# A change to a kernel

A Trainium2 kernel in raw Bass. Each change is traced through the code before it is run; then its result is given, and at the end why.

## The inputs

From the reference program:

~~~python
D_MODEL = 1024
BATCH = 1
SEQ = 512
DEPTH = 1
SSM_HEADS = 16
SSM_HEAD_DIM = 64
SSM_WIDTH = SSM_HEADS * SSM_HEAD_DIM
SSM_GROUPS = 2
SSM_STATE = 128
CONV_WIDTH = 4
CHUNK = 128
CONV_DIM = SSM_WIDTH + 2 * SSM_GROUPS * SSM_STATE
ATT_HEADS = 16
ATT_HEAD_DIM = 64
ATT_WIDTH = ATT_HEADS * ATT_HEAD_DIM
Q_BLOCK = 128
MIX_WIDTH = SSM_WIDTH + ATT_WIDTH
D_FF = 4 * D_MODEL
SPLITS = [SSM_WIDTH,
          SSM_WIDTH + CONV_DIM,
          SSM_WIDTH + CONV_DIM + SSM_HEADS,
          SSM_WIDTH + CONV_DIM + SSM_HEADS + ATT_WIDTH,
          SSM_WIDTH + CONV_DIM + SSM_HEADS + 2 * ATT_WIDTH,
          SSM_WIDTH + CONV_DIM + SSM_HEADS + 3 * ATT_WIDTH]
IN_COLS = SPLITS[-1] + ATT_HEADS
DEEPNORM_ALPHA = (2.0 * DEPTH) ** 0.25
DEEPNORM_BETA = (8.0 * DEPTH) ** -0.25
LN_EPS = 1e-5
RMS_EPS = 1e-5
HEAD_DIM = 64
N_Q_HEADS = 8
N_KV_HEADS = 2
Q_REP = N_Q_HEADS // N_KV_HEADS
ATTN_WIDTH = N_Q_HEADS * HEAD_DIM
KV_WIDTH = N_KV_HEADS * HEAD_DIM
WINDOW = 128
def setup_inputs(seed=0):
    out = dict(first_inputs(seed))
    for name, value in second_inputs(seed + 1).items():
        if name != "x":
            out[name + "_2"] = value
    return out
def setup_inputs(seed=0):
    import zlib
    import numpy as np
    out = dict(_drawn_inputs(seed))
    spreads = {}
    factors = {'conv_b': 6.241,
     'ln1_b': 2.981,
     'ln2_b': 3.117,
     'b_in_2': 3.012,
     'sinks_2': 50.595,
     'ln_v_g_2': 5.92,
     'ln_v_b_2': 25.869,
     'b_spatial_2': 4.199,
     'b_router_2': 3.664,
     'b_gate_2': 8.0,
     'b_up_2': 8.0,
     'b_down_2': 6.376,
     'ln2_b_2': 2.851,
     'b_out_2': 2.905}
    for name, (base, spread) in spreads.items():
        noise = np.random.default_rng([zlib.crc32(name.encode()), seed]).standard_normal(out[name].shape)
        drawn = base * np.exp(spread * noise) if base else spread * noise
        out[name] = __import__('jax').numpy.asarray(drawn.astype(out[name].dtype))
    for name, factor in factors.items():
        out[name] = (out[name] * factor).astype(out[name].dtype)
    return out
~~~

## The kernel

This version passes the check below. Parts that the changes do not touch are left out, as marked.

~~~python
from contextlib import ExitStack
import concourse.bass as bass
from concourse import mybir
F32 = mybir.dt.float32
BF16 = mybir.dt.bfloat16
I32 = mybir.dt.int32
U32 = mybir.dt.uint32
ALU = mybir.AluOpType
ACT = mybir.ActivationFunctionType
AX_X = mybir.AxisListType.X
P = 128
D = 1024
S = 512
T = S // P
KB = D // P
HALF = 512
# ... lines 17 to 27 left out
ALPHA = 2.0 ** 0.25
EPS = 1e-5
NEG = -1e30
EXPERTS = 32
# ... lines 32 to 35 left out
TOP_K = 4
CAP = 64
MAX_SLOTS = S * TOP_K // CAP + EXPERTS - 1
LIST = MAX_SLOTS + 1
# ... lines 40 to 46 left out
def plan_weights(A):
# ... lines 48 to 52 left out
    gates = 0
# ... lines 54 to 77 left out
class Weights:
    def __init__(self, nc, ctx, A):
# ... lines 80 to 82 left out
        self.landed = [ctx.enter_context(nc.semaphore(f"weights_landed{i}")) for i in range(RING)]
# ... lines 84 to 123 left out
    def step(ins):
        count[0] += 1
        ins.then_inc(sem, 1)
        eng.wait_ge(sem, count[0])
    return step
def bc_mid(ap, n):
    return ap.unsqueeze(1).to_broadcast([ap.shape[0], n, ap.shape[-1]])
def bc_last(ap, n):
    return ap.unsqueeze(2).to_broadcast([ap.shape[0], ap.shape[-1], n])
# ... lines 133 to 135 left out
def stage_prepare(nc, A, G):
    with ExitStack() as ctx:
        def sb(name, shape, dt=F32):
            return ctx.enter_context(nc.sbuf_tensor(name, shape, dt))
        sem = G.sem
# ... lines 141 to 152 left out
        ps = G.ps
# ... lines 154 to 283 left out
def stage_streams(nc, A, G):
    with ExitStack() as ctx:
        def sb(name, shape, dt=F32):
            return ctx.enter_context(nc.sbuf_tensor(name, shape, dt))
        sem = G.sem
        ps = G.ps
# ... lines 290 to 301 left out
        gates = sb("gate_rows", [P, 2, HALF])
# ... lines 303 to 523 left out
def stage_mixer(nc, A, G):
# ... lines 525 to 528 left out
    with ExitStack() as ctx:
        def sb(name, shape, dt=F32):
            return ctx.enter_context(nc.sbuf_tensor(name, shape, dt))
        sem = G.sem
        ps = G.ps
        B_PROJ, B_LOG, B_TR, B_X, B_Y, B_PV = 0, 2, 4, 5, 6, 7
# ... lines 535 to 881 left out
        def sem(x):
            return G.sem(f"{name}_{x}")
        self.nc, self.G, self.gain, self.shift = nc, G, gain, shift
        self.u_ok, self.var_ok, self.root_ok = sem("u_ok"), sem("var_ok"), sem("root_ok")
        self.normed, self.step, self.gain_in = sem("normed"), sem("step"), sem("gain_in")
# ... lines 887 to 895 left out
        nc, X = self.nc, self.G.X
# ... lines 897 to 907 left out
        nc, X = self.nc, self.G.X
# ... lines 909 to 913 left out
        nc, X = self.nc, self.G.X
# ... lines 915 to 920 left out
def stage_out(nc, A, G):
    with ExitStack() as ctx:
        def sb(name, shape, dt=F32):
            return ctx.enter_context(nc.sbuf_tensor(name, shape, dt))
        sem = G.sem
        ps = G.ps
# ... lines 927 to 929 left out
        sq_ok, added, ss_done, ss_read, rt_ok, r_ok, scaled = (sem(x) for x in (
# ... lines 931 to 967 left out
        def _(pe):
# ... lines 969 to 985 left out
            def turn_x(t):
                pe.wait_ge(ln.ready, t + 1)
                for k in range(KB):
                    m = nc.tensor.transpose(ps[:, TURN[t][k // 4], (k % 4) * P:(k % 4 + 1) * P], G.X[:, t, k * P:(k + 1) * P],
                                            G.ident[:])
                m.then_inc(turned, 1)
# ... lines 992 to 1060 left out
class SevenProducts:
# ... lines 1062 to 1069 left out
    def product(self, f, name, j):
        return 14 * f + 2 * self.ORDER.index(name) + j + 1
# ... lines 1072 to 1094 left out
def stage_ffn(nc, A, G):
    with ExitStack() as ctx:
        def sb(name, shape, dt=F32):
            return ctx.enter_context(nc.sbuf_tensor(name, shape, dt))
        sem = G.sem
        ps = G.ps
# ... lines 1101 to 1170 left out
        def _(pe):
# ... lines 1172 to 1221 left out
            def turn_x(t):
                pe.wait_ge(ln.ready, t + 1)
                if t >= 2:
                    pe.wait_ge(h_ok, 2 * (t - 1))
                for k in range(KB):
                    m = nc.tensor.transpose(ps[:, 2 * (t % 2) + k // 4, (k % 4) * P:(k % 4 + 1) * P],
                                            G.X[:, t, k * P:(k + 1) * P], G.ident[:])
                m.then_inc(turned, 1)
# ... lines 1230 to 1253 left out
        def _(dve):
# ... lines 1255 to 1298 left out
            def down(g):
                f = 2 * g + 1
                y = lambda name: y_operand(f, name)
                def keep(*names):
                    for name in names if g else ():
                        for j in range(2):
                            rows = kept(name)[:, j, :]
                            dve.wait_ge(seven.done, seven.product(f, name, j))
                            seven.wait_kept(dve, g - 1, name, j)
                            nc.vector.tensor_tensor(rows, rows, bank(f, name, j), ALU.add).then_inc(seven.kept_dve, 1)
                for h in range(2):
                    G.W.wait(dve, ("down", g, h))
                seven.t_first(dve, f, y)
                keep("P1", "P2")
                seven.t_second(dve, f, y)
                keep("P3", "P7", "P6", "P5", "P4")
# ... lines 1315 to 1362 left out
def stage_second(nc, A, G):
    NB = 2 * T
    with ExitStack() as ctx:
        def sb(name, shape, dt=F32):
            return ctx.enter_context(nc.sbuf_tensor(name, shape, dt))
        sem = G.sem
        ps = G.ps
# ... lines 1370 to 1417 left out
        def _(pool):
# ... lines 1419 to 1427 left out
            for n in range(NB):
# ... lines 1429 to 1433 left out
                if n == NB - 2:
                    pool.wait_ge(q["gn_mid"], 1)
                    for i, op in ((0, ALU.mult), (1, ALU.add)):
                        nc.gpsimd.tensor_tensor(g[:], g[:], bc_mid(lnr[:, i, :], T), op).then_inc(q["gn_ok"], 1)
                        pool.wait_ge(q["gn_ok"], i + 1)
        @block.scalar
        def _(act):
# ... lines 1441 to 1444 left out
            for n in range(NB):
# ... lines 1446 to 1452 left out
                x.then_inc(q["exp_ok"], 1)
# ... lines 1454 to 1469 left out
            for b in range(2):
                act.wait_ge(q["sgT_done"], 2 * b + 2)
                nc.scalar.copy(mixT[:, 4 + 2 * b + 1, :], ps[:, 4 + 2 * b + 1, :]).then_inc(q["sgT_ok"], 1)
# ... lines 1473 to 1486 left out
        def _(pe):
# ... lines 1488 to 1523 left out
            def logits(n):
                blk, kv = n // 2, n % 2
                if n:
                    pe.wait_ge(q["exp_ok"], n)
# ... lines 1528 to 1549 left out
            def values(n):
# ... lines 1551 to 1554 left out
                for h in range(4):
                    out = ps[HEAD * (h % 2):HEAD * (h % 2) + HEAD, 6, (h // 2) * P:(h // 2 + 1) * P]
                    first = 0 if blk else 1
# ... lines 1558 to 1561 left out
            def spatial_turned():
# ... lines 1563 to 1565 left out
                nc.tensor.transpose(ps[:, 7, 0:8], bsp_rows[:], G.ident[0:8, 0:8]).then_inc(q["wt_done"], 1)
# ... lines 1567 to 1569 left out
            def spatial_gate():
# ... lines 1571 to 1573 left out
                pe.wait_ge(q["exp_ok"], NB)
# ... lines 1575 to 1609 left out
            def turn_x(t):
                pe.wait_ge(ln.ready, t + 1)
                if t:
                    pe.wait_ge(q["h_ok"], 2 * t)
                for k in range(KB):
                    m = nc.tensor.transpose(ps[:, 4 + k // 4, (k % 4) * P:(k % 4 + 1) * P], G.X[:, t, k * P:(k + 1) * P],
                                            G.ident[:])
                m.then_inc(q["turned"], 1)
# ... lines 1618 to 1639 left out
        def _(dve):
# ... lines 1641 to 1679 left out
            def inverse(n):
                dve.wait_ge(q["esink_ok"], n + 1)
                dve.wait_ge(q["exp_ok"], n + 1)
                sm(nc.vector.tensor_tensor(st[:, 4, :], st[:, 2, :], st[:, 3, :], ALU.add))
                nc.vector.reciprocal(st[:, 5, :], st[:, 4, :]).then_inc(q["rinv_ok"], 1)
# ... lines 1685 to 1687 left out
            def spatial_weights():
                dve.wait_ge(q["wt_done"], 1)
                for h in range(2):
                    nc.vector.tensor_tensor(wspT[:, 4 * h:4 * h + 4, :], ps[:, 4 + h, :].rearrange("p (g n) -> p g n", n=P),
                                            bc_mid(G.tri[:], 4), ALU.mult).then_inc(q["wt_ok"], 1)
                nc.vector.tensor_copy(bsp[:], ps[:, 7, 0:8]).then_inc(q["wt_ok"], 1)
            def gate_mean():
                dve.wait_ge(q["gelu_ok"], T)
                nc.vector.tensor_reduce(gs[:, 0, :], g3, AX_X, ALU.add).then_inc(q["gn_mid2"], 1)
# ... lines 1697 to 1704 left out
            def gate_scaled():
                dve.wait_ge(q["groot_ok"], 1)
                step(nc.vector.reciprocal(gs[:, 3, :], gs[:, 2, :]))
                nc.vector.tensor_tensor(g3, g3, bc_last(gs[:, 3, :], HEAD), ALU.mult).then_inc(q["gn_mid"], 1)
            sm = chain(dve, q["sm_step"])
            for n in range(NB):
# ... lines 1711 to 1721 left out
                first = 0 if n // 2 else 1
# ... lines 1723 to 1745 left out
            def finish(t):
# ... lines 1747 to 1754 left out
                nc.vector.tensor_scalar(mv[:, t, 2:3], mv[:, t, 1:2], EPS, None, ALU.add).then_inc(ln.var_ok, 1)
                nc.vector.scalar_tensor_tensor(out=x, in0=x, scalar=mv[:, t, 0:1], in1=ln.gb[:, 0, :], op0=ALU.subtract,
                                               op1=ALU.mult).then_inc(ln.normed, 1)
                dve.wait_ge(ln.root_ok, t + 1)
# ... lines 1759 to 1773 left out
            dve.wait_ge(ln.gain_in, 32)
# ... lines 1775 to 1786 left out
def stage_route(nc, A, G):
    TK = T * TOP_K
    E = EXPERTS
    ctx = G.stage
    def sb(name, shape, dt=F32):
        return ctx.enter_context(nc.sbuf_tensor(name, shape, dt))
    sem = G.sem
    ps = G.ps
    X = G.experts
    top, idx, neg = G.top, G.top_at, G.neg_top
    iota, rank, steps, tok, tok2, upper, place = G.iota, G.rank, G.steps, G.tok, G.tok2, G.upper, G.place
    idxf = sb("choice_expert", [P, T, TOP_K])
    ex = sb("gate_exp", [P, T, TOP_K])
    gsum = sb("gate_sum", [P, 2, T])
    oh = sb("choice_onehot", [P, TK, E])
    pick = sb("picked", [P, TK, E])
    mem = sb("members", [P, T, E])
# ... lines 1804 to 1811 left out
    colhot = sb("col_onehot", [P, TK, P])
    slothot = sb("slot_token_gate", [P, TK, 2, LIST])
    G.late_tiles = [colhot[:, 4 * n:4 * n + 4, :].rearrange("p a s -> p (a s)") for n in range(4)]
# ... lines 1815 to 1823 left out
    before = sb("slots_before", [E, E])
    Z = sb("slot_places", [E, LIST])
    upto = sb("upto_row", [P, 2, E])
    sef = sb("slot_expertf", [P, LIST])
    new = sb("slot_new", [P, LIST])
# ... lines 1829 to 1841 stand in the diff
        sp.dma_start(X.b_down[:], A["b_down_2"][0]).then_inc(X.down_rows_in, 16)
        X.prefetch(sp)
# ... lines 1844 to 1852 stand in the diff
    def _(act):
        for m, name in enumerate(("b_gate_2", "b_up_2")):
            act.dma_start(X.b_rows[:, m, :], A[name][0]).then_inc(X.rows_in[m], 16)
# ... lines 1856 to 1879 stand in the diff
        pe.wait_ge(tab_ok, 1)
# ... lines 1881 to 1900 stand in the diff
        nc.vector.memset(new[:, 0:1], 0.0)
        step(nc.vector.tensor_copy(idxf[:], idx[:, :, 0:TOP_K]))
        step(nc.vector.tensor_tensor(oh[:], bc_mid(iota[:, 0:E], TK), bc_last(idxf[:].rearrange("p t k -> p (t k)"), E),
# ... lines 1904 to 1918 stand in the diff
                                       op1=ALU.subtract)
        step(nc.vector.tensor_tensor(sq[:], nrow[0:E, :], eye, ALU.mult))
        nc.vector.tensor_scalar(key[:, 0:FIXED], numbers[:, 0:FIXED], -1.0, None, ALU.mult)
        step(nc.vector.tensor_reduce(n_col[:], sq[:], AX_X, ALU.add))
        step(nc.vector.tensor_tensor(sq[:], key[:], eye, ALU.mult))
        step(nc.vector.tensor_reduce(k_col[:], sq[:], AX_X, ALU.add))
        step(nc.vector.tensor_scalar(sq[:], key[:], k_col[:, 0:1], None, ALU.is_gt))
        step(nc.vector.tensor_reduce(r_col[:], sq[:], AX_X, ALU.add))
        step(nc.vector.tensor_scalar(M[:], place[:], r_col[:, 0:1], None, ALU.is_equal))
        step(nc.vector.tensor_tensor(sq[:], M[:], numbers, ALU.mult))
        step(nc.vector.tensor_reduce(p_col[:], sq[:], AX_X, ALU.add))
# ... lines 1930 to 1936 stand in the diff
            x = nc.vector.tensor_tensor(pick4[:, t], oh4[:, t], bc_mid(ps[:, 1, t * E:(t + 1) * E], TOP_K), ALU.mult)
        dve.wait_ge(hop, 1)
        nc.vector.tensor_scalar(before[:], ps[0:E, 6, 0:E], p_col[:, 0:1], n_col[:, 0:1], ALU.is_gt, ALU.mult)\
            .then_inc(before_ok, 1)
        step(x)
        step(nc.vector.tensor_reduce(sel[:], pick[:], AX_X, ALU.add))
        dve.wait_ge(hop, 2)
# ... lines 1944 to 1953 stand in the diff
        choice_gates = G.gates[:].rearrange("p t k -> p (t k)")
        for h in range(2):
            at = slice(8 * h, 8 * h + 8)
            nc.vector.tensor_tensor(colhot[:, at, :], bc_mid(rank[:], 8), bc_last(col[:, at], P), ALU.is_equal)
            step(nc.vector.tensor_tensor(slothot[:, at, 0, :], bc_mid(iota[:, 0:LIST], 8), bc_last(sl[:, at], LIST),
                                         ALU.is_equal))
            step(nc.vector.tensor_tensor(slothot[:, at, 1, :], slothot[:, at, 0, :], bc_last(choice_gates[:, at], LIST),
# ... lines 1961 to 1974 left out
        dve.wait_ge(hop, 4)
        step(nc.vector.tensor_scalar(sef[:], ps[:, 7, 4 * E:4 * E + LIST], float(E - 1), None, ALU.min))
        nc.vector.tensor_scalar(G.slot_bias[:], sef[:], 2.0 * KB, None, ALU.mult)
        nc.vector.tensor_scalar(G.slot_need[:], sef[:], 16.0, 16.0, ALU.mult, ALU.add)
# ... lines 1979 to 1987 stand in the diff
class Experts:
    MATS = 3
    PARTS = 4
    B_BIAS = 2
    def __init__(self, nc, ctx, A, G):
        self.nc, self.A = nc, A
        self.ring = ctx.enter_context(nc.sbuf_tensor("expert_ring", [P, self.MATS + 1, KB, D], F32))
        self.bias_T = ctx.enter_context(nc.sbuf_tensor("expert_bias_T", [P, EXPERTS * 2 * KB], F32))
# ... lines 1996 to 1999 left out
        self.xg = ctx.enter_context(nc.sbuf_tensor("slot_x", [P, HALF], F32))
        self.ids = ctx.enter_context(nc.sbuf_tensor("slot_ids", [P, 1], I32))
        self.down_rows_in = ctx.enter_context(nc.semaphore("down_bias_rows_in"))
        self.share_T = ctx.enter_context(nc.sbuf_tensor("gate_matrix_T", [EXPERTS, S], F32))
        self.landed = [[ctx.enter_context(nc.semaphore(f"expert_landed{m}_{c}")) for c in range(self.PARTS)]
                       for m in range(self.MATS)]
    def load(self, sp, m, c, e, place=None):
        w = self.A[("w_gate_2", "w_up_2", "w_down_2")[m]][0]
        k0, nk = c * KB // self.PARTS, KB // self.PARTS
        src = w[bass.ds(e, 1), k0 * P:(k0 + nk) * P, :].rearrange("a (p k) n -> p (a k) n", p=P)
# ... lines 2010 to 2016 stand in the diff
        pe.wait_ge(self.rows_in[m], 16)
        for k in range(KB):
            rows = paired_rows(self.b_rows[:, m, (k % 2) * HALF:(k % 2 + 1) * HALF], k // 2)
            x = self.nc.tensor.matmul(ps[:, self.B_BIAS, (m * KB + k) * EXPERTS:(m * KB + k + 1) * EXPERTS],
                                      rows, self.place_onehot[:], start=True, stop=True)
        return x
# ... lines 2023 to 2026 left out
def stage_experts(nc, A, G):
    X = G.experts
    PARTS = X.PARTS
    ctx = G.stage
    def sb(name, shape, dt=F32):
        return ctx.enter_context(nc.sbuf_tensor(name, shape, dt))
    sem = G.sem
    ps = G.ps
    xg, ids = X.xg, X.ids
    xTg = sb("slot_xT_gate", [P, 4, P])
    gate_tok, up_tok, y = G.late_tiles[0:3]
    gt, up, sg = (x.rearrange("p (k c) -> p k c", c=CAP) for x in G.late_tiles[3:6])
    hT, xTu = (x.rearrange("p (j n) -> p j n", n=P) for x in G.late_tiles[6:8])
# ... lines 2040 to 2046 stand in the diff
    final_hot = [G.hT[:, m, :] for m in range(2)]
    y_last = gate_tok
    away, final_at = sb("tile_starts", [P, T]), sb("final_token_at", [P, 2, T])
# ... lines 2050 to 2056 stand in the diff
    stats = sb("ln2b_stats", [P, T, 2, 6])
    mv = sb("ln2b_mv", [P, T, 4])
    gain_shift = G.hT[:, 4:8, :].rearrange("p (a k) s -> p a (k s)", a=2)
    moved = [sem(f"ex_gate_moved{c}") for c in range(PARTS)]
    used = [[sem(f"ex_{x}_used{c}") for c in range(PARTS)] for x in ("gate", "up", "down")]
    q["g_done"], q["u_done"], q["d_done"] = (x[PARTS - 1] for x in used)
    B_G, B_U, B_D, B_X, B_GT, B_UT = 0, 1, 2, 3, 4, 5
    lower, higher = slice(0, CAP), slice(CAP, P)
    block = G.block
    def loop(eng, body, ending=None):
# ... lines 2067 to 2073 left out
    def need(eng, i):
        src = G.slot_need[0:1, i:i + 1] if isinstance(i, int) else G.slot_need[0:1, bass.ds(i, 1)]
        return eng.value_load(src, min_val=16, max_val=16 * EXPERTS)
    @block.sync
    def _(sp):
# ... lines 2079 to 2081 left out
        sp.wait_ge(G.list_ok, 1)
# ... lines 2083 to 2097 left out
        for a, name in enumerate(("ln2_g_2", "ln2_b_2")):
            sp.dma_start(gain_shift[:, a, :], A[name][0:1, :].to_broadcast([P, D])).then_inc(q["gain_in"], 16)
        for t in range(T):
            sp.wait_ge(q["scaled"], t + 1)
            sp.dma_start(A["out"][0, t * P:(t + 1) * P, :], G.X[:, t, :]).then_inc(q["out_done"], 16)
        sp.wait_ge(q["out_done"], 16 * T)
    @block.gpsimd
    def _(pool):
# ... lines 2106 to 2109 left out
        def gather(i):
            at = slice(i, i + 1) if isinstance(i, int) else bass.ds(i, 1)
            nc.gpsimd.tensor_copy(ids[:], G.slot_tokens[:, at]).then_inc(q["ids_ok"], 1)
            pool.wait_ge(q["ids_ok"], i + 1)
            hold(i)
            nc.gpsimd.indirect_dma_start(xg[:], None, G.h_dram[:, :], bass.IndirectOffsetOnAxis(ids[:, 0:1], 0))\
                .then_inc(G.xg_in, 16)
        def body(i, first):
            pool.wait_ge(q["x_turned"], i + 1)
            gather(i + 1)
        nc.gpsimd.memset(tick[:, 0:2], 0.0).then_inc(q["tick_ok"], 1)
        pool.wait_ge(q["tick_ok"], 1)
# ... lines 2122 to 2127 stand in the diff
        pool.wait_ge(G.xg_in, last * 16 + 32)
        for c in range(PARTS):
            pool.wait_ge(moved[c], last)
        pool.wait_ge(G.y_out, before * 32)
        nc.gpsimd.tensor_tensor(tick[:, 2:3], tick[:, 0:1], tick[:, 0:1], ALU.add).then_inc(q["stored"], 1)
        pool.wait_ge(q["stored"], 1)
        for n in range(T * TOP_K):
            if n == KB:
                pool.wait_ge(q["g_done"], last + 1)
                nc.gpsimd.tensor_tensor(tick[:, 2:3], tick[:, 0:1], tick[:, 0:1], ALU.add).then_inc(q["stored"], 1)
                pool.wait_ge(q["stored"], 2)
# ... lines 2139 to 2141 left out
    def _(act):
# ... lines 2143 to 2148 left out
        def x_for_gate(i):
            act.wait_ge(q["x_turned"], i + 1)
            nc.scalar.copy(flat(xTg), ps[:, B_X, :]).then_inc(q["xg_ok"], 1)
        def x_for_up(i):
            nc.scalar.copy(flat(xTu), ps[:, B_X, :]).then_inc(q["xu_ok"], 1)
        def gate_copy(i):
            act.wait_ge(q["g_done"], i + 1)
            if not (isinstance(i, int) and i == 0):
                act.wait_ge(q["g_turned"], i)
            nc.scalar.copy(side_by_side(gate_tok), paired(ps[:, B_G, :])).then_inc(q["g_copied"], 1)
        def up_copy(i):
            act.wait_ge(q["u_done"], i + 1)
            if not (isinstance(i, int) and i == 0):
                act.wait_ge(q["u_turned"], i)
            nc.scalar.copy(side_by_side(up_tok), paired(ps[:, B_U, :])).then_inc(q["u_copied"], 1)
        def sigmoid(i):
            act.wait_ge(q["g_clamped"], i + 1)
            nc.scalar.activation(sg, gt, ACT.Sigmoid, scale=1.702).then_inc(q["sg_ok"], 1)
        def store(i):
            act.wait_ge(q["y_ok"], i + 1)
# ... lines 2169 to 2171 left out
        def move_gate(i):
            at = G.slot_source[0:1, i:i + 1] if isinstance(i, int) else G.slot_source[0:1, bass.ds(i, 1)]
            source = act.value_load(at, min_val=0, max_val=3 * KB * D)
            landed = need(act, i)
            flat_ring = X.ring[:].rearrange("p m k n -> p (m k n)")
            size = KB * D // PARTS
            for c in range(PARTS):
                act.wait_ge(X.landed[0][c], landed)
                nc.scalar.copy(flat_ring[:, c * size:(c + 1) * size], flat_ring[:, bass.ds(source + c * size, size)])\
                    .then_inc(moved[c], 1)
        def body(i, first):
            gate_copy(i)
            x_for_gate(i + 1)
            move_gate(i + 1)
            if not (isinstance(i, int) and i == 0):
                store(i - 1)
# ... lines 2188 to 2199 stand in the diff
            up_copy(i)
        loop(act, body, ending)
        nc.scalar.activation(tick[:, 3:4], tick[:, 0:1], ACT.Sqrt).then_inc(q["root_ok"], 1)
        for t in range(T):
            act.wait_ge(q["var_ok"], t + 1)
            nc.scalar.activation(mv[:, t, 2:3], mv[:, t, 2:3], ACT.Sqrt).then_inc(q["root_ok"], 1)
    @block.tensor
    def _(pe):
# ... lines 2208 to 2212 left out
        def turn_x(i, prologue=False):
            pe.wait_ge(G.xg_in, i * 16 + 16)
            if not prologue:
                pe.wait_ge(q["xu_ok"], i)
            turn(xg, B_X, "x_turned")
        def turn_gate(i):
            pe.wait_ge(q["g_copied"], i + 1)
            if not (isinstance(i, int) and i == 0):
                pe.wait_ge(q["g_biased"], i)
            turn(gate_tok, B_GT, "g_turned")
        def turn_up(i):
            pe.wait_ge(q["u_copied"], i + 1)
            if not (isinstance(i, int) and i == 0):
                pe.wait_ge(q["u_biased"], i)
            turn(up_tok, B_UT, "u_turned")
        def product(lhs, bank, m, parts, landed, slot=None):
            for c in parts:
                if slot is None:
                    pe.wait_ge(X.landed[m][c], landed)
                else:
                    pe.wait_ge(moved[c], slot)
                for k in range(c * KB // PARTS, (c + 1) * KB // PARTS):
                    for h in range(2):
                        x = nc.tensor.matmul(ps[h * CAP:(h + 1) * CAP, bank, :],
                                             lhs[:, k % 4, (k // 4) * CAP:(k // 4 + 1) * CAP],
                                             X.ring[:, m, k, h * HALF:(h + 1) * HALF],
                                             start=(k == 0), stop=(k == KB - 1))
                x.then_inc(used[m][c], 1)
# ... lines 2241 to 2276 stand in the diff
            for h in range(2):
                rows = slice(h * CAP, (h + 1) * CAP)
                m = nc.tensor.matmul(ps[:, SUMS[t] + h, :], hot[rows, t * P:(t + 1) * P], rows_from[rows, :],
                                     start=start, stop=stop)
            return m
        def gathered(t):
            for k in range(TOP_K):
# ... lines 2284 to 2289 left out
        pe.wait_ge(q["bias_added"], T)
        pe.wait_ge(q["y_ok"], last)
# ... lines 2292 to 2294 left out
        pe.wait_ge(q["g_biased"], last + 1)
        pe.wait_ge(q["u_biased"], last + 1)
        from_slot(0, y, final_hot[1], True, False)
        pe.wait_ge(q["y_ok"], last + 1)
# ... lines 2299 to 2305 left out
    def _(dve):
# ... lines 2307 to 2312 left out
        def gate(i):
            cols = columns(i, 0)
            dve.wait_ge(q["g_turned"], i + 1)
            nc.vector.tensor_tensor(gt, turned_product(B_GT), cols, ALU.add).then_inc(q["g_biased"], 1)
            dve.wait_ge(q["g_biased"], i + 1)
# ... lines 2318 to 2332 left out
        def result(i, first, to=y):
            dve.wait_ge(q["d_done"], i + 1)
            if not first and to is y:
                dve.wait_ge(G.y_out, i * 32)
            at = slice(i, i + 1) if isinstance(i, int) else bass.ds(i, 1)
            nc.vector.tensor_scalar(to, ps[:, B_D, :], G.slot_gates[:, at], None, ALU.mult).then_inc(q["y_ok"], 1)
# ... lines 2339 to 2346 stand in the diff
            result(i - 1, first)
# ... lines 2348 to 2358 stand in the diff
        for m in range(2):
            nc.vector.tensor_scalar(final_at[:, m, :], away[:], G.slot_place[:, bass.ds(last - m, 1)], None, ALU.add)\
                .then_inc(at_ok, 1)
        for m in range(2):
            dve.wait_ge(at_ok, m + 1)
            nc.vector.tensor_tensor(final_hot[m].rearrange("p (t n) -> p t n", n=P), bc_mid(G.iota[:], T),
                                    bc_last(final_at[:, m, :], P), ALU.is_equal).then_inc(hot_ok, 1)
        step = chain(dve, q["step"])
        def add_rows(t):
            x = G.X[:, t, :]
            for k in range(TOP_K):
                dve.wait_ge(row_in[t * TOP_K + k], 16)
                step(nc.vector.tensor_tensor(x, x, plain(t * TOP_K + k), ALU.add))
        dve.wait_ge(q["bias_added"], T)
# ... lines 2373 to 2376 left out
        dve.wait_ge(q["gain_in"], 32)
        for t in range(T):
# ... lines 2379 to 2386 left out
            nc.vector.tensor_scalar(mv[:, t, 2:3], mv[:, t, 1:2], EPS, None, ALU.add).then_inc(q["var_ok"], 1)
            nc.vector.scalar_tensor_tensor(out=x, in0=x, scalar=mv[:, t, 0:1], in1=gain_shift[:, 0, :], op0=ALU.subtract,
                                           op1=ALU.mult).then_inc(q["centred"], 1)
            dve.wait_ge(q["root_ok"], t + 2)
            step(nc.vector.reciprocal(mv[:, t, 3:4], mv[:, t, 2:3]))
            dve.wait_ge(q["centred"], t + 1)
            nc.vector.scalar_tensor_tensor(out=x, in0=x, scalar=mv[:, t, 3:4], in1=gain_shift[:, 1, :], op0=ALU.mult,
                                           op1=ALU.add).then_inc(q["scaled"], 1)
def make_shared(nc, ctx, A):
    def sb(name, shape, dt=F32):
        return ctx.enter_context(nc.sbuf_tensor(name, shape, dt))
    def sem(name):
        return ctx.enter_context(nc.semaphore(name))
    G = Shared()
    G.ps = ctx.enter_context(nc.psum_tensor("banks", [P, 8, HALF], F32))
    G.ident, G.tri, G.strict, G.ones, G.late = (sb(x, [P, P]) for x in ("ident", "tri", "strict", "ones", "late"))
    G.ident_bf, G.causal_bf, G.before_bf = (sb(x, [P, P], BF16) for x in ("ident_bf", "causal_bf", "before_bf"))
    G.pcol = sb("param_cols", [P, P])
    G.mod2 = sb("mod2_cols", [P, 2 * KB])
    G.c_act = sb("c_act", [P, KB])
    G.hT = sb("hT", [P, KB, S])
    G.sums_dram = nc.dram_tensor("running_sums", [32, S], F32)
    G.h_dram = nc.dram_tensor("h_halves", [2 * S, HALF], F32)
    G.y_dram = nc.dram_tensor("expert_rows", [LIST * CAP, D], F32)
    G.h_out, G.y_out, G.y_zeroed = sem("h_out"), sem("y_out"), sem("y_zeroed")
    G.sums_out, G.decays_ok, G.dtf_in = sem("sums_out"), sem("decays_ok"), sem("dtf_in")
    G.gate_bias_in, G.xg_in = sem("gate_bias_in"), sem("xg_in")
    G.router_in = sem("router_in")
# ... lines 2415 to 2417 left out
        G.stage = ctx
        G.block = ctx.enter_context(nc.Block())
        stage_route(nc, A, G)
        stage_experts(nc, A, G)
def run_stage(nc, A, G, stage, last=False):
    with ExitStack() as ctx:
        made = []
        def sem(name):
            made.append(ctx.enter_context(nc.semaphore(name)))
            return made[-1]
        G.sem = sem
# ... lines 2429 to 2435 left out
def build(nc, A):
    with ExitStack() as ctx:
        G = make_shared(nc, ctx, A)
        def sbc(c, name, shape, dt=F32):
            return c.enter_context(nc.sbuf_tensor(name, shape, dt))
        with ExitStack() as first:
            G.W = Weights(nc, first, A)
            with ExitStack() as gates:
# ... lines 2444 to 2458 left out
                G.X = ctx.enter_context(nc.sbuf_tensor("X", [P, T, D], F32, side="right"))
# ... lines 2460 to 2469 left out
            G.iota, G.rank, G.steps, G.tok, G.tok2, G.upper, G.place = (
                ctx.enter_context(nc.sbuf_tensor("route_" + name, shape, F32, side="right"))
# ... lines 2472 to 2475 left out
        G.gates = sbc(ctx, "choice_gates", [P, T, TOP_K])
        G.choice_row = sbc(ctx, "choice_row", [P, T * TOP_K], I32)
        G.slot_tokens = sbc(ctx, "slot_tokens", [P, LIST], I32)
        G.slot_bias = sbc(ctx, "slot_bias_at", [P, LIST], I32)
        G.slot_need = sbc(ctx, "slot_need", [P, LIST], I32)
        G.end_slot = sbc(ctx, "end_slot", [P, EXPERTS], I32)
        G.slot_gates = sbc(ctx, "slot_gates", [P, LIST])
        G.slot_place = sbc(ctx, "slot_token_place", [P, LIST])
        G.order = sbc(ctx, "expert_order", [P, EXPERTS], I32)
        G.slot_source = sbc(ctx, "slot_source", [P, LIST], I32)
        G.last_slot = sbc(ctx, "last_slot", [P, 2], I32)
# ... lines 2487 to 2513 left out
~~~

## The check

Each version is built for the chip and then run in the instruction-level simulator with its race detector on. The run must end, and the outputs must be finite and agree with the reference within bounds. A version can fail by a data race, a semaphore race, a deadlock, NaN or inf, wrong values, a read of memory that it has not written, or a refusal by the build. The simulator fills memory that was never written with NaN and refuses most reads of bytes that still belong to an earlier tile.

## Change 1, to the kernel above

~~~diff
--- before.py
+++ after.py
@@ -1829,13 +1829,19 @@
     names = "step exp_ok mem_ok cnt_done hot_ok hot_used list_done".split()
     q = {x: sem("rt_" + x) for x in names}
     share = sb("gate_matrix", [P, T, E])
+    others, first_at = sb("not_in_first", [P, T]), sb("first_slot_at", [P, T])
+    first_hot = G.hT[:, 4, :].rearrange("p (t s) -> p t s", t=T)
+    others_ok, first_hot_ok, first_listed, first_ids_ok = (sem("rt_" + x) for x in (
+        "not_in_first_ok", "first_hot_ok", "first_listed", "first_ids_ok"))
     place_list_ok = G.place_list_ok = sem("rt_token_place_ok")
-    place_ok, tab_ok, before_ok, Z_ok, hop, list_ok, ids_ok = (sem("rt_" + x) for x in (
-        "place_ok", "tab_ok", "before_ok", "slot_places_ok", "hop", "list_ok", "ids_ok"))
-    G.list_ok = list_ok
-    share_ok, share_turned, tables_ok = (sem("rt_" + x) for x in ("share_ok", "share_turned", "gate_matrix_T_ok"))
+    place_ok, tab_ok, before_ok, Z_ok, hop, list_ok = (sem("rt_" + x) for x in (
+        "place_ok", "tab_ok", "before_ok", "slot_places_ok", "hop", "list_ok"))
+    G.list_ok, G.list_done = list_ok, q["list_done"]
+    G.share_turned = share_turned = sem("rt_share_turned")
+    share_ok, tables_ok = (sem("rt_" + x) for x in ("share_ok", "gate_matrix_T_ok"))
     G.share_T_ok = tables_ok
     G.bias_sum = sem("rt_bias_sum")
+    bias_turned = G.bias_turned = sem("rt_bias_turned")
     block = G.block
     @block.sync
     def _(sp):
@@ -1844,9 +1850,7 @@
     @block.gpsimd
     def _(pool):
         pool.wait_ge(G.h_out, 16 * T)
-        pool.wait_ge(list_ok, 1)
-        nc.gpsimd.tensor_copy(X.ids[:], G.slot_tokens[:, 0:1]).then_inc(ids_ok, 1)
-        pool.wait_ge(ids_ok, 1)
+        pool.wait_ge(first_ids_ok, 1)
         nc.gpsimd.indirect_dma_start(X.xg[:], None, G.h_dram[:, :], bass.IndirectOffsetOnAxis(X.ids[:, 0:1], 0))\
             .then_inc(G.xg_in, 16)
     @block.scalar
@@ -1856,24 +1860,21 @@
         for t in range(T):
             nc.scalar.activation(ex[:, t, :], top[:, t, 0:TOP_K], ACT.Exp, bias=neg[:, t:t + 1],
                                  accum_out=gsum[:, 0, t:t + 1]).then_inc(q["exp_ok"], 1)
-        act.wait_ge(share_turned, 1)
-        nc.scalar.copy(X.share_T[:], ps[0:E, 5, :]).then_inc(tables_ok, 1)
-        act.wait_ge(tables_ok, 1)
     @block.tensor
     def _(pe):
         pe.wait_ge(q["mem_ok"], 1)
-        for t in range(T):
-            m = nc.tensor.matmul(ps[:, 2, 0:E], G.ones[:], mem[:, t, :], start=(t == 0), stop=(t == T - 1))
-        m.then_inc(q["cnt_done"], 1)
         for t in range(T):
             for b in range(t):
                 nc.tensor.matmul(ps[:, 1, t * E:(t + 1) * E], G.ones[:], mem[:, b, :], start=(b == 0), stop=False)
             m = nc.tensor.matmul(ps[:, 1, t * E:(t + 1) * E], G.strict[:], mem[:, t, :], start=(t == 0), stop=True)
         m.then_inc(q["cnt_done"], 1)
-        pe.wait_ge(share_ok, 1)
         for t in range(T):
-            x = nc.tensor.transpose(ps[0:E, 5, t * P:(t + 1) * P], share[:, t, :], G.ident[:])
-        x.then_inc(share_turned, 1)
+            m = nc.tensor.matmul(ps[:, 2, 0:E], G.ones[:], mem[:, t, :], start=(t == 0), stop=(t == T - 1))
+        m.then_inc(q["cnt_done"], 1)
+        pe.wait_ge(first_hot_ok, 1)
+        for t in range(T):
+            m = nc.tensor.matmul(ps[:, 3, 0:1], first_hot[:, t, :], tok2[:, t:t + 1], start=(t == 0), stop=(t == T - 1))
+        m.then_inc(first_listed, 1)
         one = G.ones[0:E, :]
         pe.wait_ge(place_ok, 1)
         nc.tensor.matmul(ps[:, 6, 0:E], one, diag[:], start=True, stop=True).then_inc(hop, 1)
@@ -1881,20 +1882,23 @@
         nc.tensor.matmul(ps[:, 7, 0:2 * E], one, tab[:].rearrange("p a e -> p (a e)"), start=True, stop=True)
         nc.tensor.matmul(ps[0:E, 7, 2 * E:2 * E + 1], tab[:, 0, :], G.ones[0:E, 0:1], start=True, stop=True)\
             .then_inc(hop, 1)
+        X.turn_bias(pe, ps, 0)
         pe.wait_ge(before_ok, 1)
         nc.tensor.matmul(ps[:, 6, 2 * E:3 * E], one, before[:], start=True, stop=True).then_inc(hop, 1)
         pe.wait_ge(Z_ok, 1)
         nc.tensor.matmul(ps[:, 7, 4 * E:4 * E + LIST], one, Z[:], start=True, stop=True).then_inc(hop, 1)
-        pe.wait_ge(tables_ok, 1)
-        pe.wait_ge(X.down_rows_in, 16)
-        X.bias_product(ps, 0, 4).then_inc(G.bias_sum, 1)
-        X.bias_product(ps, 1, 0).then_inc(G.bias_sum, 1)
+        X.turn_bias(pe, ps, 1).then_inc(bias_turned, 1)
+    def list_products(pe):
+        pe.wait_ge(share_ok, 1)
+        for t in range(T):
+            x = nc.tensor.transpose(ps[0:E, 5, t * P:(t + 1) * P], share[:, t, :], G.ident[:])
+        x.then_inc(share_turned, 1)
         for c in range(TK):
             pe.wait_ge(q["hot_ok"], c // 8 + 1)
-            x = nc.tensor.matmul(ps[:, 3, 0:2 * LIST], colhot[:, c, :],
+            x = nc.tensor.matmul(ps[:, 7, 8 * E:8 * E + 2 * LIST], colhot[:, c, :],
                                  slothot[:, c].rearrange("p a s -> p (a s)"), start=(c == 0), stop=(c == TK - 1))
         x.then_inc(q["list_done"], 1)
-        X.turn_bias(pe, ps, 0)
+    G.list_products = list_products
     @block.vector
     def _(dve):
         step = chain(dve, q["step"])
@@ -1904,15 +1908,19 @@
                                      ALU.is_equal))
         nc.vector.tensor_reduce(mem[:], oh[:].rearrange("p (t k) e -> p t e k", k=TOP_K), AX_X, ALU.add)\
             .then_inc(q["mem_ok"], 1)
-        dve.wait_ge(q["exp_ok"], T)
-        step(nc.vector.reciprocal(gsum[:, 1, :], gsum[:, 0, :]))
-        step(nc.vector.tensor_tensor(G.gates[:], ex[:], bc_last(gsum[:, 1, :], TOP_K), ALU.mult))
-        step(nc.vector.tensor_tensor(pick[:], oh[:], bc_last(G.gates[:].rearrange("p t k -> p (t k)"), E), ALU.mult))
-        nc.vector.tensor_reduce(share[:], pick[:].rearrange("p (t k) e -> p t e k", k=TOP_K), AX_X, ALU.add)\
-            .then_inc(share_ok, 1)
+        dve.wait_ge(q["mem_ok"], 1)
+        nc.vector.tensor_scalar(others[:], mem[:, :, 0], -float(2 * S), float(2 * S), ALU.mult, ALU.add).then_inc(others_ok, 1)
+        dve.wait_ge(others_ok, 1)
         dve.wait_ge(q["cnt_done"], 1)
+        step(nc.vector.tensor_tensor(first_at[:], ps[:, 1, 0:T * E].rearrange("p (t e) -> p t e", e=E)[:, :, 0], others[:],
+                                     ALU.add))
+        nc.vector.tensor_tensor(first_hot, bc_mid(rank[:], T), bc_last(first_at[:], P), ALU.is_equal)\
+            .then_inc(first_hot_ok, 1)
+        dve.wait_ge(q["cnt_done"], 2)
         step(nc.vector.tensor_tensor(cmpn[:], bc_last(ps[:, 2, 0:E], MOST - 1), bc_mid(steps[:], E), ALU.is_gt))
         step(nc.vector.tensor_reduce(nrow[:], cmpn[:], AX_X, ALU.add))
+        dve.wait_ge(first_listed, 1)
+        nc.vector.tensor_scalar(X.ids[:], ps[:, 3, 0:1], upper[:, 0:1], None, ALU.add).then_inc(first_ids_ok, 1)
         step(nc.vector.tensor_scalar(nrow[:], nrow[:], 1.0, None, ALU.add))
         eye, numbers, own = G.ident[0:E, 0:E], iota[0:E, 0:E], tok[0:E, 0:1]
         nc.vector.scalar_tensor_tensor(out=key[:], in0=nrow[0:E, :], scalar=float(E), in1=numbers, op0=ALU.mult,
@@ -1930,7 +1938,6 @@
         nc.vector.tensor_scalar(diag[:], eye, p_col[:, 0:1], None, ALU.mult).then_inc(place_ok, 1)
         nc.vector.tensor_scalar(tab[:, 0, :], numbers, p_col[:, 0:1], n_col[:, 0:1], ALU.is_ge, ALU.mult)
         nc.vector.tensor_scalar(tab[:, 1, :], M[:], own, None, ALU.mult).then_inc(tab_ok, 1)
-        dve.wait_ge(q["cnt_done"], 2)
         oh4 = oh[:].rearrange("p (t k) e -> p t k e", k=TOP_K)
         pick4 = pick[:].rearrange("p (t k) e -> p t k e", k=TOP_K)
         for t in range(T):
@@ -1944,10 +1951,17 @@
         nc.vector.tensor_copy(upto[:], ps[:, 7, 0:2 * E].rearrange("p (a e) -> p a e", e=E))
         step(nc.vector.tensor_copy(u_col[:], ps[0:E, 7, 2 * E:2 * E + 1]))
         nc.vector.tensor_scalar(Z[:], iota[0:E, 0:LIST], u_col[:, 0:1], None, ALU.is_ge).then_inc(Z_ok, 1)
+        dve.wait_ge(q["exp_ok"], T)
+        step(nc.vector.reciprocal(gsum[:, 1, :], gsum[:, 0, :]))
+        step(nc.vector.tensor_tensor(G.gates[:], ex[:], bc_last(gsum[:, 1, :], TOP_K), ALU.mult))
+        step(nc.vector.tensor_tensor(pick[:], oh[:], bc_last(G.gates[:].rearrange("p t k -> p (t k)"), E), ALU.mult))
+        nc.vector.tensor_reduce(share[:], pick[:].rearrange("p (t k) e -> p t e k", k=TOP_K), AX_X, ALU.add)\
+            .then_inc(share_ok, 1)
         step(nc.vector.tensor_tensor(cmpp[:], bc_last(sel[:], MOST - 1), bc_mid(steps[:], TK), ALU.is_ge))
         step(nc.vector.tensor_reduce(over[:], cmpp[:], AX_X, ALU.add))
         nc.vector.scalar_tensor_tensor(out=col[:], in0=over[:], scalar=-float(CAP), in1=sel[:], op0=ALU.mult, op1=ALU.add)
         dve.wait_ge(hop, 3)
+        dve.wait_ge(share_ok, 1)
         step(nc.vector.tensor_tensor(pick[:], oh[:], bc_mid(ps[:, 6, 2 * E:3 * E], TK), ALU.mult))
         step(nc.vector.tensor_reduce(sl[:], pick[:], AX_X, ALU.add))
         step(nc.vector.tensor_tensor(sl[:], sl[:], over[:], ALU.add))
@@ -1979,9 +1993,9 @@
         step(nc.vector.tensor_tensor(new[:, 1:], sef[:, 1:], sef[:, 0:LIST - 1], ALU.subtract))
         nc.vector.tensor_scalar(G.slot_source[:], new[:], float(3 * KB * D), None, ALU.mult)
         dve.wait_ge(q["list_done"], 1)
-        nc.vector.tensor_copy(G.slot_gates[:], ps[:, 3, LIST:2 * LIST])
-        nc.vector.tensor_scalar(G.slot_place[:], ps[:, 3, 0:LIST], 0.5, None, ALU.mult).then_inc(place_list_ok, 1)
-        nc.vector.tensor_scalar(G.slot_tokens[:], ps[:, 3, 0:LIST], upper[:, 0:1], None, ALU.add).then_inc(list_ok, 1)
+        nc.vector.tensor_copy(G.slot_gates[:], ps[:, 7, 8 * E + LIST:8 * E + 2 * LIST])
+        nc.vector.tensor_scalar(G.slot_place[:], ps[:, 7, 8 * E:8 * E + LIST], 0.5, None, ALU.mult).then_inc(place_list_ok, 1)
+        nc.vector.tensor_scalar(G.slot_tokens[:], ps[:, 7, 8 * E:8 * E + LIST], upper[:, 0:1], None, ALU.add).then_inc(list_ok, 1)
 def paired_rows(src, j):
     half = src[:, (j // 2) * 2 * P:(j // 2 + 1) * 2 * P]
     return half.rearrange("p (n k) -> p k n", k=2)[:, j % 2, :]
@@ -2010,7 +2024,7 @@
         sp.dma_start(self.ring[:, m if place is None else place, k0:k0 + nk, :], src).then_inc(self.landed[m][c], 16)
     def bias_product(self, ps, t, b):
         for h in range(2):
-            x = self.nc.tensor.matmul(ps[:, b + h, :], self.share_T[:, t * P:(t + 1) * P],
+            x = self.nc.tensor.matmul(ps[:, b[h], :], self.share_T[:, t * P:(t + 1) * P],
                                       self.b_down[:, h * HALF:(h + 1) * HALF], start=True, stop=True)
         return x
     def turn_bias(self, pe, ps, m):
@@ -2040,7 +2054,7 @@
     tick = sb("tick", [1, 4])
     names = ("tick_ok ids_ok x_turned xg_ok xu_ok g_copied u_copied g_turned u_turned g_biased g_clamped sg_ok gated "
              "u_biased u_clamped hT_ok bias_added "
-             "y_ok stored bias_turned bias_ok gain_in var_ok root_ok centred scaled step out_done").split()
+             "y_ok stored bias_ok gain_in var_ok root_ok centred scaled step out_done").split()
     q = {x: sem("ex_" + x) for x in names}
     held = sem("ex_held")
     row_in = [sem(f"ex_row_in{c}") for c in range(T * TOP_K)]
@@ -2050,7 +2064,7 @@
     away_ok, at_ok, hot_ok, summed, merged = (sem("ex_" + x) for x in (
         "tile_starts_ok", "final_token_ok", "final_hot_ok", "tile_summed", "tile_merged"))
     SUMS = (4, 2, 6, 0)
-    BIAS_BANKS = (4, 0, 6, 6)
+    BIAS_BANKS = ((6, 7), (2, 5), (6, 7), (2, 5))
     BY_DVE = 2
     def plain(n):
         return X.ring[:, X.MATS, n, :] if n < KB else X.ring[:, 0, n - KB, :]
@@ -2122,6 +2136,7 @@
         nc.gpsimd.memset(tick[:, 2:3], 0.0).then_inc(held, 1)
         nc.gpsimd.memset(tick[:, 3:4], 0.0).then_inc(q["ids_ok"], 1)
         pool.wait_ge(q["x_turned"], 1)
+        pool.wait_ge(G.list_ok, 1)
         gather(1)
         last = loop(pool, body)
         before = pool.value_load(G.last_slot[0:1, 1:2], min_val=EXPERTS - 2, max_val=MAX_SLOTS - 2)
@@ -2188,12 +2203,21 @@
             sigmoid(i)
             up_copy(i)
             x_for_up(i + 1)
-        act.wait_ge(q["bias_turned"], 1)
+        act.wait_ge(G.bias_turned, 1)
         nc.scalar.copy(X.bias_T[:].rearrange("p (e q) -> p q e", q=2 * KB),
                        ps[:, X.B_BIAS, :].rearrange("p (q e) -> p q e", e=EXPERTS)).then_inc(q["bias_ok"], 1)
         x_for_gate(0)
+        act.wait_ge(G.share_turned, 1)
+        nc.scalar.copy(X.share_T[:], ps[0:EXPERTS, 5, :]).then_inc(G.share_T_ok, 1)
+        act.wait_ge(G.list_done, 1)
         x_for_up(0)
-        body(0, True)
+        gate_copy(0)
+        act.wait_ge(G.list_ok, 1)
+        move_gate(1)
+        sigmoid(0)
+        up_copy(0)
+        x_for_gate(1)
+        x_for_up(1)
         def ending(i):
             gate_copy(i)
             sigmoid(i)
@@ -2241,36 +2265,43 @@
         def down(i, landed, free):
             pe.wait_ge(q["hT_ok"], i + 1)
             if isinstance(i, int) and i == 0:
-                pe.wait_ge(q["bias_ok"], 1)
+                pe.wait_ge(q["bias_added"], T)
             if free:
                 pe.wait_ge(q["y_ok"], i)
             product(hT, B_D, 2, range(PARTS), landed)
         def body(i, first):
-            zero = isinstance(i, int) and i == 0
             now = need(pe, i)
-            before = None if zero else need(pe, i - 1)
+            before = need(pe, i - 1)
             pe.wait_ge(q["xg_ok"], i + 1)
-            if not zero:
-                pe.wait_ge(q["g_copied"], i)
-            product(xTg, B_G, 0, range(PARTS // 2), now, None if zero else i)
-            if not zero:
-                turn_up(i - 1)
+            pe.wait_ge(q["g_copied"], i)
+            product(xTg, B_G, 0, range(PARTS // 2), now, i)
+            if first:
+                pe.wait_ge(q["bias_added"], T)
+            turn_up(i - 1)
             turn_x(i + 1)
-            product(xTg, B_G, 0, range(PARTS // 2, PARTS), now, None if zero else i)
-            if not zero:
-                down(i - 1, before, not first)
+            product(xTg, B_G, 0, range(PARTS // 2, PARTS), now, i)
+            down(i - 1, before, not first)
             turn_gate(i)
             pe.wait_ge(q["xu_ok"], i + 1)
-            if not zero:
-                pe.wait_ge(q["u_copied"], i)
+            pe.wait_ge(q["u_copied"], i)
             product(xTu, B_U, 1, range(PARTS), now)
-        X.turn_bias(pe, ps, 1).then_inc(q["bias_turned"], 1)
-        pe.wait_ge(G.place_list_ok, 1)
-        X.bias_product(ps, 2, 6).then_inc(G.bias_sum, 1)
-        pe.wait_ge(q["bias_added"], 3)
-        X.bias_product(ps, 3, 6).then_inc(G.bias_sum, 1)
         turn_x(0, True)
-        body(0, True)
+        pe.wait_ge(q["xg_ok"], 1)
+        product(xTg, B_G, 0, range(PARTS), 16)
+        G.list_products(pe)
+        pe.wait_ge(X.down_rows_in, 16)
+        pe.wait_ge(G.share_T_ok, 1)
+        pe.wait_ge(G.list_ok, 1)
+        X.bias_product(ps, 0, (6, 7)).then_inc(G.bias_sum, 1)
+        turn_gate(0)
+        pe.wait_ge(q["xu_ok"], 1)
+        product(xTu, B_U, 1, range(PARTS), 16)
+        pe.wait_ge(q["bias_ok"], 1)
+        X.bias_product(ps, 1, (2, 5)).then_inc(G.bias_sum, 1)
+        for t in range(2, T):
+            pe.wait_ge(q["bias_added"], t - 1)
+            X.bias_product(ps, t, BIAS_BANKS[t]).then_inc(G.bias_sum, 1)
+        turn_x(1)
         last = loop(pe, body)
         turn_up(last)
         def from_slot(t, rows_from, hot, start, stop):
@@ -2339,8 +2370,9 @@
         def add_bias(t):
             dve.wait_ge(G.bias_sum, t + 1)
             x = G.X[:, t, :].rearrange("p (h n) -> p h n", h=2)
-            b = BIAS_BANKS[t]
-            nc.vector.scalar_tensor_tensor(out=x, in0=x, scalar=ALPHA, in1=ps[:, b:b + 2, :], op0=ALU.mult, op1=ALU.add)\
+            b, c = BIAS_BANKS[t]
+            nc.vector.scalar_tensor_tensor(out=x, in0=x, scalar=ALPHA, in1=ps[:, b:c + 1:c - b, :], op0=ALU.mult,
+                                           op1=ALU.add)\
                 .then_inc(q["bias_added"], 1)
         def body(i, first):
             hidden(i - 1)
@@ -2348,11 +2380,13 @@
             dve.wait_ge(q["hT_ok"], i)
             gate(i)
         dve.wait_ge(G.h_out, 16 * T)
-        for t in range(T):
-            add_bias(t)
+        dve.wait_ge(G.list_ok, 1)
         nc.vector.tensor_scalar(away[:], G.iota[:, 0:T], -float(P), None, ALU.mult).then_inc(away_ok, 1)
+        add_bias(0)
         dve.wait_ge(q["bias_ok"], 1)
         gate(0)
+        for t in range(1, T):
+            add_bias(t)
         last = loop(dve, body)
         dve.wait_ge(away_ok, 1)
         dve.wait_ge(G.place_list_ok, 1)
~~~

### Trace

1. The diff, hunk by hunk.
- Route setup: adds `others`, `first_at`, `first_hot` (in `G.hT[:, 4, :]`) and four semaphores. `ids_ok` goes; `share_turned`, `bias_turned` and `list_done` are exposed on G.
- Pool, route: the first gather waits `first_ids_ok`.
- ACT, route: the `share_T` copy leaves.
- PE, route: bank 1 counts precede bank 2 counts; a first-slot product goes to bank 3; `turn_bias` 0 and 1 go to bank 2. Share transposes (bank 5) and list products (now bank 7, columns 8E onward) move to `list_products`.
- DVE, route: first-slot ids come early, gates and `share` later; list reads move to bank 7.
- `bias_product` takes a bank pair; `BIAS_BANKS` is `((6, 7), (2, 5), (6, 7), (2, 5))`.
- Pool, experts: waits `list_ok` before `gather(1)`.
- ACT and PE, experts: slot 0 is written out instead of `body(0, True)`; DVE waits `list_ok` and adds bias 1 to 3 after `gate(0)`.

2. Sizes. `MAX_SLOTS` = 512*4/64 + 31 = 63, so LIST = 64. Bank 7 holds `tab` in columns 0 to 63, `u_col` at 64, Z in 128 to 191, the list in 256 to 383. All fit in 512. `first_hot` is 4*128 = 512 columns, which is S. The two new tiles take 16 data bytes per partition each.

3. Are the first ids right? `others` is 1024 for a non-member of expert 0 and 0 for a member. `first_at` adds the count before the token, so only members with counts 0 to 63 can match a rank below 64. The product with `tok2` gives twice the token, and `upper` is added as in the `slot_tokens` line. Slot 0 needs expert 0. Keys `0:FIXED` are `-numbers`, below every other key (at least 32 - 31 = 1); the table `place` turns that rank into a place, but its fill is left out. That is consistent with a prefetch made without the routing, though the table itself cannot be checked.

4. The ids chain. PE signals `cnt_done` 1 after bank 1. DVE waits `others_ok` and `cnt_done` 1, reads bank 1, writes `first_hot`. PE waits `first_hot_ok`, writes bank 3 and signals `first_listed`; DVE writes `X.ids`; Pool waits `first_ids_ok`. DVE's `cnt_done` 2 wait depends only on `mem_ok`. No cycle. SP's later gain load into `G.hT[:, 4:8, :]` follows `sp.wait_ge(G.list_ok, 1)`, after DVE's `first_listed` wait, so it cannot overtake PE's read.

5. Bank 2: could `turn_bias(0)` overwrite counts still needed? It follows `tab_ok`, and `cmpn` was read and waited for by `step` long before. ACT copies after `bias_turned`, and `bias_product(1)` waits `bias_ok`. Closed. `start=True` on successive column ranges is harmless: by the Trainium skill's PSUM page it clears bits, not data, and each of these is a complete group.

6. `pick` reuse. `sel` is reduced under `step` before gates rewrite `pick`; the `share` reduction reads it, and `dve.wait_ge(share_ok, 1)` precedes the next overwrite. Closed.

7. Aliased tiles. `gate_tok` is `late_tiles[0]`, part of `colhot`, which PE's list products read. ACT waits `G.list_done` before `x_for_up(0)` and `gate_copy(0)`. `x_for_gate(0)` writes the separate tile `xTg`. Closed.

8. Slot 0 across engines.
- PE: `turn_x(0)`; `xg_ok` 1; gate product with landed 16; list; `share_T_ok`; `list_ok`; bias 0; `turn_gate(0)`; up product; bias 1; bias 2 after `bias_added` 1; bias 3 after 2; `turn_x(1)`.
- ACT: bias copy; `x_for_gate(0)`; share copy; `list_done`; `x_for_up(0)`; `gate_copy(0)`; `move_gate(1)`; `sigmoid(0)`; `up_copy(0)`; x for slot 1.
- DVE: `list_ok`; bias 0; `gate(0)`; bias 1, 2, 3.
`gate(0)` waits `g_turned` 1, which needs `g_copied` 1 from ACT, available after `list_done`. `turn_x(1)` needs `xu_ok` 1 and `xg_in` 32; Pool has passed `x_turned` 1 and `list_ok`. No cycle in the printed lines. The bodies of `loop` and `hold` are left out.

9. Slot 0 semaphore values. `slot_need` is 16*sef + 16, so 16 for place 0: the constant agrees. `move_gate(1)` raises each `moved[c]` to 1, which `product(..., i)` waits for at i = 1. Pool's `ids_ok` goes 1, then 2 in `gather(1)`.

10. Expert banks. `turn_x(0)` writes bank 3 after `xg_in`, hence after DVE read the ids there. Bank 5: the share copy precedes bias 1 through `share_T_ok`, and `turn_up(0)` waits `bias_added` T. Bank 2: `down(0)` follows the same wait. `ps[:, 2:6:3, :]` picks banks 2 and 5; `ps[:, 6:8:1, :]` picks 6 and 7. Closed.

11. Bank 7: do list writes meet a DVE read of that bank? PE writes `ps[:, 7, 8 * E:8 * E + 2 * LIST]` from c = 0 after `hot_ok` 1, and c = 8 to 15 after `hot_ok` 2. DVE, after producing both halves, does `dve.wait_ge(hop, 4)` and reads `ps[:, 7, 4 * E:4 * E + LIST]` into `sef`. `hop` 4 was signalled before `list_products`, so it holds back nothing. The printed `dve.wait_ge(q["list_done"], 1)` comes after the `sef` read. Columns 128 to 191 and 256 to 383 are disjoint bytes, but one bank in all four quadrants. Before the change the list was in bank 3.

12. Does something else order that pair? PE's waits between `hop` 4 and the list are `rows_in[1]`, `xg_in`, `xg_ok`, landed weights, `share_ok` and `hot_ok`. Every DVE signal behind them precedes the `sef` read. The other direction needs `list_done`, which is too late. Lines 1961 to 1974 are left out; no printed wait orders the pair. The Trainium skill's PSUM page says a TensorE write and a VectorE read in one bank and quadrant at once raise PSUM_COLLISION even at disjoint columns, and that guarding must be by bank.

13. Could timing hide it? PE first has sixteen 512-column fp32 matmuls for gate slot 0, while DVE builds one-hots and reaches `sef`. DVE may well finish first, so an actual overlap is likely only on some schedules. A detector that goes by overlap in time or by bytes would stay silent; one that goes by order and bank reports it.

14. Weighing. Ids, aliases, values and waits close. One fault stands: bank 7 is written by the list products while DVE's `sef` read is unordered with them. It is possible rather than certain to be met, since the bytes are disjoint and the likely timing is favourable. The forecast is a PSUM bank conflict, held with moderate confidence.

Verdict before the run: it fails with a data race (chance of passing: 47 in 100).

### Result

The version failed with a data race.

~~~text
PsumBankConflict: PSUM bank conflict (core 0): PE WRITE(banks) and the earlier DVE READ(banks) both use PSUM bank 7, partitions 0-31, and nothing orders them: the earlier instruction is DVE instruction #1190 and engine PE is only synchronized with DVE instructions through #1175.
Prior Instruction I-7065 : DVE TensorScalarPtr wait:S[rt_hop]>=4 out=[dt.float32@slot_expertf_set:[[64, 128], [1, 64]]] in=[dt.float32@banks_set+3712:[[4096, 128], [1, 64]], 31] op0=AluOpType.min reverse0=False op1=AluOpType.bypass reverse1=False apply_transpose=False is_tensor_scalar_addr=False is_scalar_tensor_tensor=False is_tensor_tensor_scan=False negate_second_output=False  update:S[rt_step]++1
Current Instruction I-10054 :  PE Matmult wait:S[rt_hot_ok]>=1 out=[dt.float32@banks_set+3840:[[4096, 128], [1, 128]]] in=[dt.float32@slot_token_gate_set:[[2048, 128], [1, 128]], dt.float32@col_onehot_set:[[2048, 128], [1, 128]]] start_tensor_calc=True stop_tensor_calc=False tile_size=(128, 128) tile_position=(0, 0) 
~~~

## Trying a fix

Steps 11 and 12 found this fault: offsets 3712 and 3840 are columns 128 and 256 of bank 7; DVE #1190 is the `sef` read, outside PE's #1175. The list needs another bank: bank 4 is idle until `turn_gate(0)`, which PE issues after `list_ok`.

~~~diff
--- before.py
+++ after.py
@@ -1896,5 +1896,5 @@
         for c in range(TK):
             pe.wait_ge(q["hot_ok"], c // 8 + 1)
-            x = nc.tensor.matmul(ps[:, 7, 8 * E:8 * E + 2 * LIST], colhot[:, c, :],
+            x = nc.tensor.matmul(ps[:, 4, 0:2 * LIST], colhot[:, c, :],
                                  slothot[:, c].rearrange("p a s -> p (a s)"), start=(c == 0), stop=(c == TK - 1))
         x.then_inc(q["list_done"], 1)
@@ -1994,7 +1994,7 @@
         nc.vector.tensor_scalar(G.slot_source[:], new[:], float(3 * KB * D), None, ALU.mult)
         dve.wait_ge(q["list_done"], 1)
-        nc.vector.tensor_copy(G.slot_gates[:], ps[:, 7, 8 * E + LIST:8 * E + 2 * LIST])
-        nc.vector.tensor_scalar(G.slot_place[:], ps[:, 7, 8 * E:8 * E + LIST], 0.5, None, ALU.mult).then_inc(place_list_ok, 1)
-        nc.vector.tensor_scalar(G.slot_tokens[:], ps[:, 7, 8 * E:8 * E + LIST], upper[:, 0:1], None, ALU.add).then_inc(list_ok, 1)
+        nc.vector.tensor_copy(G.slot_gates[:], ps[:, 4, LIST:2 * LIST])
+        nc.vector.tensor_scalar(G.slot_place[:], ps[:, 4, 0:LIST], 0.5, None, ALU.mult).then_inc(place_list_ok, 1)
+        nc.vector.tensor_scalar(G.slot_tokens[:], ps[:, 4, 0:LIST], upper[:, 0:1], None, ALU.add).then_inc(list_ok, 1)
 def paired_rows(src, j):
     half = src[:, (j // 2) * 2 * P:(j // 2 + 1) * 2 * P]
~~~

The list products and the `sef` read then use different banks. The three list reads wait for `list_done`, and PE waits for `list_ok` before it reuses bank 4 in `turn_gate(0)`. The 128 columns fit, and no wait or tile is added. The remaining risk is a left-out use of bank 4 or a later fault that the run had not reached, such as one in the rearranged slot 0. A pass is likelier than not. Chance of passing: 82 in 100.

The patched version passed the check.

The run confirms that the list products and the `sef` read no longer conflict and that this schedule meets no later fault; the patched version was not run on a chip. The patch cures the fault: it adds no wait and gives up no overlap or early id. That bank 4 "is idle" holds for the printed lines only. By the printed lines bank 1 would also do, though it was not run: DVE's reads of it come before the one-hots that PE waits for, and the up product follows `list_ok`.

## Why change 1 failed

The rule that decides the case is that a TensorE write and a VectorE read must be ordered, or kept apart, by bank and quadrant, whatever their columns. It comes from the Trainium skill's PSUM page. By that page an overlap in time raises PSUM_COLLISION and a colliding read mostly returns wrong data, so on a chip the result can be wrong whenever the two meet. Before the change the list had bank 3, apart from the slot places.

The trace in hindsight. Steps 11 and 12 decided it. Step 12 rested partly on left-out lines between `slothot` and `dve.wait_ge(hop, 4)`; the message settles that nothing there orders the pair. Step 13 left open how the detector works: it reports missing order by bank, so the likely timing gave no cover. Step 3 could not check the fill of `place`, and step 8 left `loop` and `hold` unseen; the patched version leaves the early ids and the written-out slot 0 as they were and passes, so neither doubt hid a fault that this check meets.

To carry over. When a PSUM product moves to other columns of a bank in use, list every other engine's access to that bank and quadrant and find the wait that orders each; disjoint columns do not help. A producer's semaphore raised before a later read on the same engine does not cover that read.
